# A change to a kernel

A Trainium2 kernel in Tile. Each change is traced through the code before it is run; then its result is given, and at the end why.

## The inputs

From the reference program:

~~~python
D_MODEL = 1024
BATCH = 1
SEQ = 512
DEPTH = 2
HEAD_DIM = 64
ROT_DIM = HEAD_DIM // 4
ROPE_THETA = 500000.0
DIFF_HEADS = 4
DIFF_VDIM = 2 * HEAD_DIM
DIFF_QK_WIDTH = DIFF_HEADS * 2 * HEAD_DIM
DIFF_V_WIDTH = DIFF_HEADS * DIFF_VDIM
DIL_HEADS = 8
DIL_WIDTH = DIL_HEADS * HEAD_DIM
DIL_PATTERNS = ((128, 1), (512, 4), (2048, 16))
RNN_WIDTH = D_MODEL
LRU_BLOCKS = 16
LRU_BLOCK = RNN_WIDTH // LRU_BLOCKS
LRU_C = 8.0
CONV_WIDTH = 4
N_BRANCHES = 3
Q_BLOCK = 128
MEM_TOKENS = 256
XATTN_HEADS = 4
XATTN_HEAD_DIM = D_MODEL // XATTN_HEADS
FFN_HIDDEN = -(-8 * D_MODEL // (3 * 256)) * 256
DEEPNORM_ALPHA = (2 * DEPTH) ** 0.25
DEEPNORM_BETA = (8 * DEPTH) ** -0.25
LN_EPS = 1e-5
IN_SPLITS = (DIFF_QK_WIDTH, DIFF_QK_WIDTH, DIFF_V_WIDTH, RNN_WIDTH, RNN_WIDTH,
             DIL_WIDTH, DIL_WIDTH, DIL_WIDTH, N_BRANCHES * D_MODEL)
IN_WIDTH = sum(IN_SPLITS)
kernel_name = "hybrid_diffattn_rglru_dilated_deepnorm"
_drawn_inputs = setup_inputs
def setup_inputs(seed: int = 0) -> dict:
    key = jax.random.key(seed)
    ks = iter(jax.random.split(key, 32))
    nrm = lambda shape, scale: jax.random.normal(next(ks), shape, jnp.float32) * scale
    L, D = DEPTH, D_MODEL
    u = jax.random.uniform(next(ks), (L, RNN_WIDTH), jnp.float32, minval=0.9, maxval=0.999)
    p = u ** (1.0 / LRU_C)
    lru_lambda = jnp.log(p) - jnp.log1p(-p)
    return {
        "x": nrm((BATCH, SEQ, D), 1.0),
        "mem": nrm((BATCH, MEM_TOKENS, D), 1.0),
        "w_in": nrm((L, D, IN_WIDTH), D ** -0.5),
        "lam_qk": nrm((L, 4, HEAD_DIM), 0.1),
        "diff_subln": 1.0 + nrm((L, DIFF_VDIM), 0.05),
        "conv_w": nrm((L, CONV_WIDTH, RNN_WIDTH), CONV_WIDTH ** -0.5),
        "conv_b": nrm((L, RNN_WIDTH), 0.01),
        "gate_w": nrm((L, 2, LRU_BLOCKS, LRU_BLOCK, LRU_BLOCK), LRU_BLOCK ** -0.5),
        "gate_b": nrm((L, 2, RNN_WIDTH), 0.01),
        "lru_lambda": lru_lambda,
        "w_br_a": nrm((L, DIFF_V_WIDTH, D), DIFF_V_WIDTH ** -0.5),
        "w_br_b": nrm((L, RNN_WIDTH, D), RNN_WIDTH ** -0.5),
        "w_br_c": nrm((L, DIL_WIDTH, D), DIL_WIDTH ** -0.5),
        "w_out": nrm((L, D, D), D ** -0.5 * DEEPNORM_BETA),
        "ln1_g": 1.0 + nrm((L, D), 0.02),
        "ln1_b": nrm((L, D), 0.02),
        "xq": nrm((L, D, D), D ** -0.5),
        "xkv": nrm((L, D, 2 * D), D ** -0.5),
        "xo": nrm((L, D, D), D ** -0.5 * DEEPNORM_BETA),
        "ln2_g": 1.0 + nrm((L, D), 0.02),
        "ln2_b": nrm((L, D), 0.02),
        "w_up": nrm((L, D, 2 * FFN_HIDDEN), D ** -0.5),
        "w_down": nrm((L, FFN_HIDDEN, D), FFN_HIDDEN ** -0.5 * DEEPNORM_BETA),
        "ln3_g": 1.0 + nrm((L, D), 0.02),
        "ln3_b": nrm((L, D), 0.02),
    }
def setup_inputs(seed=0):
    import zlib
    import numpy as np
    out = dict(_drawn_inputs(seed))
    spreads = {}
    factors = {'diff_subln': 5.267, 'conv_b': 6.954, 'gate_b': 64.0}
    for name, (base, spread) in spreads.items():
        noise = np.random.default_rng([zlib.crc32(name.encode()), seed]).standard_normal(out[name].shape)
        drawn = base * np.exp(spread * noise) if base else spread * noise
        out[name] = __import__('jax').numpy.asarray(drawn.astype(out[name].dtype))
    for name, factor in factors.items():
        out[name] = (out[name] * factor).astype(out[name].dtype)
    return out
~~~

## The kernel

This version passes the check below.

~~~python
import math
from contextlib import ExitStack
import numpy as np
import concourse.bass as bass
import concourse.tile as tile
from concourse import mybir
from concourse.masks import make_identity
from concourse._compat import with_exitstack
F32 = mybir.dt.float32
F32R = mybir.dt.float32r
AF = mybir.ActivationFunctionType
ALU = mybir.AluOpType
AX = mybir.AxisListType
P = 128
D = 1024
S = 512
L = 2
MEM = 256
HID = 2816
NT = S // P
KT = D // P
ALPHA = (2 * L) ** 0.25
LN_EPS = 1e-5
COEF = 0.5 / ALPHA
EPS_LN = LN_EPS / (ALPHA * ALPHA)
GROUPS = ((0, 12), (12, 10))
OFF_AQ, OFF_AK, OFF_AV, OFF_RX, OFF_RG, OFF_CQ, OFF_CK, OFF_CV, OFF_GL = (
    0, 512, 1024, 1536, 2560, 3584, 4096, 4608, 5120)
NEG = -1.0e30
NCOLS = 65
class Step:
    def __init__(self, kind, chunks, **kw):
        self.kind = kind
        self.chunks = chunks
        self.act = None
        self.post = None
        self.pre = None
        self.need = ()
        self.pairs = 3
        self.__dict__.update(kw)
def make_program():
    chunks, steps = [], []
    def ch(name, l, k0, nk, c0, nc_):
        chunks.append((name, l, k0, nk, c0, nc_))
        return len(chunks) - 1
    def tile_step(name, l, c0, act, post, n0=0, n1=S, **kw):
        c = ch(name, l, 0, KT, c0, P)
        st = Step("a", [c], act=act, post=post, nk=KT, ncol=P, off=0, n0=n0, n1=n1, **kw)
        steps.append(st)
        return st
    def group(name, l, k0, nk, c0, act, post, pairs, tokens=NT, needs=None, pre=None):
        cs = [ch(name, l, k0 + 2 * k, 2, c0, 512) for k in range(nk // 2)]
        for t in range(tokens):
            st = Step("b", cs, act=act, post=post + (t,), t=t, pairs=pairs)
            if needs:
                st.need = tuple(n.format(t=t) for n in needs)
            if pre and t == 0:
                st.pre = pre
            steps.append(st)
    for l in range(L):
        def a_heads(h0, h1):
            for h in range(h0, h1):
                tile_step("w_in", l, OFF_AQ + P * h, "x", ("rope", l, "A", h, 0), pairs=6)
                tile_step("w_in", l, OFF_AK + P * h, "x", ("rope", l, "A", h, 1), pairs=6)
        if l == 0:
            a_heads(0, 2)
            group("w_in", l, 0, KT, OFF_AV, "x", ("v", l, "A"), 6)
            a_heads(2, 4)
        else:
            group("w_in", l, 0, KT, OFF_AV, "x", ("v", l, "A"), 6,
                  needs=("x%d_3_{t}" % (l - 1),))
            a_heads(0, 4)
        group("w_in", l, 0, KT, OFF_CV, "x", ("v", l, "C"), 6)
        for u in range(4):
            tile_step("w_in", l, OFF_CQ + P * u, "x", ("rope", l, "C", u, 0))
            tile_step("w_in", l, OFF_CK + P * u, "x", ("rope", l, "C", u, 1))
        def branch(name, l, br, need):
            for n in range(0, KT, 2):
                if br == "C" and n == 0:
                    continue
                gates(l, br, n)
                if br == "C" and n == 2:
                    project(name, l, br, 0, need)
                project(name, l, br, n, need)
        def gates(l, br, n):
            for m in (n, n + 1):
                tile_step("w_in", l, OFF_GL + {"A": 0, "B": D, "C": 2 * D}[br] + P * m, "x",
                          ("gate", l, br, m))
        def project(name, l, br, n, need):
            c = ch(name, l, 0, 4, P * n, 2 * P)
            for m in (0, 1):
                st = Step("a", [c], act="o" + br, post=("merge", l, br, n + m), nk=4, ncol=2 * P,
                          off=P * m, n0=0, n1=S, need=(need,))
                steps.append(st)
        branch("w_br_a", l, "A", "oA%d" % l)
        gates(l, "C", 0)
        branch("w_br_c", l, "C", "oC%d" % l)
        for n in range(KT):
            st = tile_step("w_in", l, OFF_RX + P * n, "x", ("rx", l, n))
            if n == 0:
                st.pre = ("gw", l)
            tile_step("w_in", l, OFF_RG + P * n, "x", ("rg", l, n))
        for n in range(KT):
            tile_step("w_in", l, OFF_GL + D + P * n, "x", ("gate", l, "B", n))
        for n in range(KT):
            tile_step("w_br_b", l, P * n, "oB", ("merge", l, "B", n), need=("oB%d" % l,))
        for h in range(2):
            group("w_out", l, 0, KT, 512 * h, "m", ("ln", l, 1, h), 5,
                  pre=("mem", l) if h == 0 else None, needs=("m%d" % l,))
        for kt in range(KT):
            tile_step("xkv", l, P * kt, "mem", ("memk", l, kt), n0=0, n1=MEM, pairs=5)
        group("xkv", l, 0, KT, D, "mem", ("memv", l, 0), 6, tokens=2)
        for kt in range(KT):
            tile_step("xq", l, P * kt, "x", ("xq", l, kt), pairs=5,
                      need=tuple("x%d_1_%d" % (l, t) for t in range(NT)))
        group("xkv", l, 0, KT, D + 512, "mem", ("memv", l, 1), 6, tokens=2)
        for h in range(2):
            group("xo", l, 0, KT, 512 * h, "ox", ("ln", l, 2, h), 6,
                  needs=("ox%d_{t}" % l,))
        for gi, (j0, nj) in enumerate(GROUPS):
            if gi == 0:
                cs = [ch("w_up", l, 0, KT, HID * (i % 2) + P * (i // 2), P) for i in range(4)]
                for hf in range(2):
                    for i in range(4):
                        steps.append(Step(
                            "a", [cs[i]], act="x", nk=KT, ncol=P, off=0,
                            n0=256 * hf, n1=256 * hf + 256, bank="up%d" % i,
                            post=("up", l, i // 2, i % 2) if hf else None, pairs=6,
                            need=("x%d_2_%d" % (l, 2 * hf), "x%d_2_%d" % (l, 2 * hf + 1))))
            for j in range(j0 + (2 if gi == 0 else 0), j0 + nj):
                tile_step("w_up", l, P * j, "x", ("up", l, j, 0), pairs=6)
                tile_step("w_up", l, HID + P * j, "x", ("up", l, j, 1), pairs=6)
            for h in range(2):
                group("w_down", l, j0, nj, 512 * h, "h",
                      ("ln", l, 3, h) if gi else ("acc", l, h), 7)
    return chunks, steps
@with_exitstack
def kernel_body(
    ctx: ExitStack,
    tc: tile.TileContext,
    x_in: bass.AP,
    xT_in: bass.AP,
    memT_in: bass.AP,
    wts: bass.AP,
    cols_in: bass.AP,
    gw_in: bass.AP,
    lam_in: bass.AP,
    lnp_in: bass.AP,
    tabs_in: bass.AP,
    out: bass.AP,
):
    nc = tc.nc
    chunks, steps = make_program()
    NCH = len(chunks)
    cp = ctx.enter_context(tc.tile_pool(name="cp", bufs=1))
    big = ctx.enter_context(tc.tile_pool(name="big", bufs=1))
    psp = ctx.enter_context(tc.tile_pool(name="psp", bufs=1, space=bass.MemoryType.PSUM))
    ctx.enter_context(tc.manual_schedule())
    count = [0]
    def nm(s):
        count[0] += 1
        return "%s_%d" % (s, count[0])
    def a4(s, shape, dt=F32):
        return big.tile([P] + shape, dt, tag="a4", name=nm(s), bufs=38)
    def t2(s, width=S):
        return big.tile([P, width], F32, tag="t2", name=nm(s), bufs=14)
    def small(s):
        return big.tile([P, 16], F32, tag="sm", name=nm(s), bufs=24)
    def bank(s="ps"):
        return psp.tile([P, 512], F32, tag="bank", name=nm(s), bufs=8)
    def f(ap):
        return ap.bitcast(F32)
    V, A, G, T = nc.vector, nc.scalar, nc.gpsimd, nc.tensor
    def const(s, shape):
        return cp.tile([P] + shape, F32, tag=s, name=s)
    x_res = [const("x%d" % t, [D]) for t in range(NT)]
    tabs = const("tabs", [4, S])
    ropeC, ropeS, maskA, maskC = (tabs[:, i, :] for i in range(4))
    ident = const("ident", [P])
    cols = const("cols", [L, NCOLS])
    hb = const("hb", [L, 16])
    sp4 = const("sp4", [L, KT])
    nsp4 = const("nsp4", [L, KT])
    gain = const("gain", [L])
    neglam = const("neglam", [L])
    expo = const("expo", [1])
    def conv_w(l, k, n):
        return cols[:, l, k * 8 + n:k * 8 + n + 1]
    def conv_b(l, n):
        return cols[:, l, 32 + n:33 + n]
    last_use = [0] * NCH
    first_use = [None] * NCH
    for s, st in enumerate(steps):
        for c in st.chunks:
            last_use[c] = s
            if first_use[c] is None:
                first_use[c] = s
    raws, hi, lo = {}, {}, {}
    ptr = {"raw": 0, "split": 0}
    RAW_AHEAD = 3
    def load_raw():
        c = ptr["raw"]
        if c >= NCH:
            return
        raws[c] = a4("raw", [1024])
        nc.sync.dma_start(raws[c], wts[c])
        ptr["raw"] += 1
    def split_chunk(s):
        c = ptr["split"]
        while ptr["raw"] <= c:
            load_raw()
        h, lw, raw = a4("whi", [1024], F32R), a4("wlo", [1024], F32R), raws.pop(c)
        A.copy(h, raw)
        if steps[s].kind == "b" and steps[s].post[0] == "ln":
            G.tensor_tensor(lw, raw, f(h), ALU.subtract)
        else:
            V.tensor_tensor(lw, raw, f(h), ALU.subtract)
        hi[c], lo[c] = h, lw
        ptr["split"] += 1
    def refill(s, pairs, limit):
        n = 0
        while ptr["split"] < NCH and n < limit:
            done = sum(1 for c in hi if last_use[c] <= s)
            if len(hi) - done >= pairs:
                break
            split_chunk(min(s, len(steps) - 1))
            n += 1
        for c in [c for c in hi if last_use[c] <= s]:
            del hi[c], lo[c]
        while ptr["raw"] < min(NCH, ptr["split"] + RAW_AHEAD):
            load_raw()
    acts = {}
    done = {}
    active, queue = [], []
    def mark(k):
        done[k] = done.get(k, 0) + 1
    goals = {}
    for l in range(L):
        goals["oA%d" % l] = goals["oC%d" % l] = 16
        goals["oB%d" % l] = KT
        goals["m%d" % l] = KT
        for t in range(NT):
            goals["ox%d_%d" % (l, t)] = 4
    def met(k):
        return done.get(k, 0) >= goals.get(k, 1)
    def step_side(g):
        try:
            next(g)
            return True
        except StopIteration:
            return False
    def advance():
        for g in list(active):
            if not step_side(g):
                active.remove(g)
        if queue:
            g = queue.pop(0)
            if step_side(g):
                active.append(g)
    def new_act(name, n):
        acts[name] = [(a4(name + "h", [2, S], F32R), a4(name + "l", [2, S], F32R))
                      for _ in range((n + 1) // 2)]
        return acts[name]
    def act_of(name, kt):
        h, lw = acts[name][kt // 2]
        return h[:, kt % 2, :], lw[:, kt % 2, :]
    def attn_a(l, h, i, qk):
        w = (i + 1) * P
        st = small("st")
        pr = [t2("pr"), t2("pr")]
        for c in range(2):
            sc = bank("sc")
            T.matmul(sc[:, :w], qk[64 * c:64 * c + 64, 0, i * P:(i + 1) * P],
                     qk[64 * c:64 * c + 64, 1, :w], start=True, stop=True)
            V.tensor_tensor_reduce(pr[c][:, :w], sc[:, :w], maskA[:, (3 - i) * P:], -0.125, -NEG,
                                   ALU.add, ALU.min, st[:, c:c + 1])
        for c in range(2):
            A.activation(pr[c][:, :w], pr[c][:, :w], AF.Exp, scale=-1.0, bias=st[:, c:c + 1],
                         accum_out=st[:, 2 + c:3 + c])
        V.reciprocal(st[:, 4:6], st[:, 2:4])
        V.tensor_scalar(st[:, 6:7], st[:, 5:6], neglam[:, l:l + 1], None, ALU.mult)
        V.tensor_scalar(pr[0][:, :w], pr[0][:, :w], st[:, 4:5], None, ALU.mult)
        V.scalar_tensor_tensor(pr[0][:, :w], pr[1][:, :w], st[:, 6:7], pr[0][:, :w],
                               ALU.mult, ALU.add)
        yield
        tp = bank("tp")
        for j in range(i + 1):
            T.transpose(tp[:, j * P:(j + 1) * P], pr[0][:, j * P:(j + 1) * P], ident)
        wT = t2("wT")
        A.copy(wT[:, :w], tp[:, :w])
        yield
        o = bank("o")
        for j in range(i + 1):
            T.matmul(o[:, :P], wT[:, j * P:(j + 1) * P], acts["vA"][j][:, h * P:(h + 1) * P],
                     start=(j == 0), stop=(j == i))
        on = t2("on")
        A.activation(on[:, P:2 * P], o[:, :P], AF.Square, scale=1.0 / math.sqrt(P),
                     accum_out=st[:, 7:8])
        V.tensor_scalar(st[:, 8:9], st[:, 7:8], LN_EPS, None, ALU.add)
        G.tensor_tensor(st[:, 9:10], st[:, 8:9], expo, ALU.pow)
        V.tensor_scalar(on[:, :P], o[:, :P], st[:, 9:10], None, ALU.mult)
        yield
        ot = bank("ot")
        T.transpose(ot[:, :P], on[:, :P], ident)
        dh, dl = (a[:, i * P:(i + 1) * P] for a in act_of("oA", h))
        A.activation(dh, ot[:, :P], AF.Copy, scale=gain[:, l:l + 1])
        V.scalar_tensor_tensor(dl, ot[:, :P], gain[:, l:l + 1], f(dh), ALU.mult, ALU.subtract)
        mark("oA%d" % l)
    def attn_c(l, u, i, qk):
        w = (i + 1) * P
        st = small("st")
        pr = [t2("pr"), t2("pr")]
        for c in range(2):
            sc = bank("sc")
            T.matmul(sc[:, :w], qk[64 * c:64 * c + 64, 0, i * P:(i + 1) * P],
                     qk[64 * c:64 * c + 64, 1, :w], start=True, stop=True)
            V.tensor_tensor_reduce(pr[c][:, :w], sc[:, :w], maskC[:, (3 - i) * P:], -0.125, -NEG,
                                   ALU.add, ALU.min, st[:, c:c + 1])
        for c in range(2):
            A.activation(pr[c][:, :w], pr[c][:, :w], AF.Exp, scale=-1.0, bias=st[:, c:c + 1],
                         accum_out=st[:, 2 + c:3 + c])
        V.reciprocal(st[:, 4:6], st[:, 2:4])
        for c in range(2):
            V.tensor_scalar(pr[c][:, :w], pr[c][:, :w], st[:, 4 + c:5 + c], None, ALU.mult)
        yield
        wT = [t2("wT"), t2("wT")]
        for c in range(2):
            tp = bank("tp")
            for j in range(i + 1):
                T.transpose(tp[:, j * P:(j + 1) * P], pr[c][:, j * P:(j + 1) * P], ident)
            A.copy(wT[c][:, :w], tp[:, :w])
        yield
        o = bank("o")
        for c in range(2):
            for j in range(i + 1):
                T.matmul(o[64 * c:64 * c + 64, :P],
                         acts["vC"][j][:, (2 * u + c) * 64:(2 * u + c + 1) * 64],
                         wT[c][:, j * P:(j + 1) * P], start=(j == 0), stop=(j == i))
        dh, dl = (a[:, i * P:(i + 1) * P] for a in act_of("oC", u))
        A.copy(dh, o[:, :P])
        V.tensor_tensor(dl, o[:, :P], f(dh), ALU.subtract)
        mark("oC%d" % l)
    def attn_x(l, h, i, q):
        st = small("st")
        sc = bank("sc")
        for k in range(2):
            T.matmul(sc[:, :MEM], q[:, k, i * P:(i + 1) * P],
                     acts["mk"][h // 2][:, 2 * (h % 2) + k, :], start=(k == 0), stop=(k == 1))
        pr = t2("pr")
        V.tensor_reduce(st[:, 0:1], sc[:, :MEM], axis=AX.X, op=ALU.max)
        V.tensor_scalar(st[:, 1:2], st[:, 0:1], -0.0625, None, ALU.mult)
        A.activation(pr[:, :MEM], sc[:, :MEM], AF.Exp, scale=0.0625, bias=st[:, 1:2],
                     accum_out=st[:, 2:3])
        V.reciprocal(st[:, 3:4], st[:, 2:3])
        V.tensor_scalar(pr[:, :MEM], pr[:, :MEM], st[:, 3:4], None, ALU.mult)
        yield
        tp = bank("tp")
        for j in range(2):
            T.transpose(tp[:, j * P:(j + 1) * P], pr[:, j * P:(j + 1) * P], ident)
        wT = t2("wT")
        A.copy(wT[:, :MEM], tp[:, :MEM])
        yield
        o = bank("o")
        for k in range(2):
            for j in range(2):
                T.matmul(o[:, k * P:(k + 1) * P],
                         acts["mv"][j][:, h * 256 + k * P:h * 256 + (k + 1) * P],
                         wT[:, j * P:(j + 1) * P], start=(j == 0), stop=(j == 1))
        oh, ol = acts["ox"][h]
        ov = o[:, :2 * P].rearrange("p (a b) -> p a b", a=2)
        A.copy(oh[:, :, i * P:(i + 1) * P], ov)
        V.tensor_tensor(ol[:, :, i * P:(i + 1) * P], ov, f(oh[:, :, i * P:(i + 1) * P]),
                        ALU.subtract)
        mark("ox%d_%d" % (l, i))
    lnst, lnp = {}, {}
    def ln_item(l, which, t, waits):
        st, xt = lnst.pop(t), x_res[t]
        gb, bb = lnp["g"], lnp["b"]
        V.bn_aggr(st[:, 12:14], st[:, 0:12])
        V.tensor_scalar(st[:, 14:15], st[:, 13:14], EPS_LN, None, ALU.add)
        G.tensor_tensor(st[:, 15:16], st[:, 14:15], expo, ALU.pow)
        V.scalar_tensor_tensor(xt, xt, st[:, 12:13], gb, ALU.subtract, ALU.mult)
        V.scalar_tensor_tensor(xt, xt, st[:, 15:16], bb, ALU.mult, ALU.add)
        if l == L - 1 and which == 3:
            nc.sync.dma_start(out[t * P:(t + 1) * P, :], xt)
            return
        for _ in range(waits):
            yield
        if t == 0:
            new_act("x", KT)
        for q in range(2):
            tp = bank("tp")
            for k in range(4):
                T.transpose(tp[:, k * P:(k + 1) * P],
                            xt[:, (4 * q + k) * P:(4 * q + k + 1) * P], ident)
            for k in range(2):
                xh, xl = acts["x"][2 * q + k]
                src = tp[:, 2 * k * P:2 * (k + 1) * P].rearrange("p (a b) -> p a b", a=2)
                dh, dl = xh[:, :, t * P:(t + 1) * P], xl[:, :, t * P:(t + 1) * P]
                A.copy(dh, src)
                V.tensor_tensor(dl, src, f(dh), ALU.subtract)
        mark("x%d_%d_%d" % (l, which, t))
    bt = {}
    def b_item(l, n):
        xc = bt.pop(("xc", n))
        yield
        gwt = acts["gw"][n // 4]
        zr, zi = bank("zr"), bank("zi")
        T.matmul(zr, gwt[:, n % 4, 0, :], xc, start=True, stop=True)
        T.matmul(zi, gwt[:, n % 4, 1, :], xc, start=True, stop=True)
        tr, ti, a, m = t2("tr"), t2("ti"), t2("a"), t2("m")
        A.activation(tr, zr, AF.Tanh, scale=0.5, bias=hb[:, l, n:n + 1])
        A.activation(ti, zi, AF.Tanh, scale=0.5, bias=hb[:, l, 8 + n:9 + n])
        A.activation(a, tr, AF.Exp, scale=nsp4[:, l, n:n + 1], bias=nsp4[:, l, n:n + 1])
        A.activation(tr, tr, AF.Tanh, scale=sp4[:, l, n:n + 1], bias=sp4[:, l, n:n + 1])
        A.activation(m, a, AF.Square)
        V.scalar_tensor_tensor(m, m, 1.0, tr, ALU.add, ALU.mult)
        V.scalar_tensor_tensor(ti, ti, 1.0, xc, ALU.add, ALU.mult)
        A.activation(m, m, AF.Sqrt, scale=0.25)
        G.tensor_tensor(ti, ti, m, ALU.mult)
        yield
        V.tensor_tensor_scan(tr, a, ti, 0.0, ALU.mult, ALU.add)
        V.scalar_tensor_tensor(tr, bt.pop(("ge", n)), 0.5, tr, ALU.mult, ALU.mult)
        dh, dl = act_of("oB", n)
        A.copy(dh, tr)
        V.tensor_tensor(dl, tr, f(dh), ALU.subtract)
        mark("oB%d" % l)
    store = {}
    def post_rope(ps, l, br, h, which):
        key = (br, h)
        if which == 0:
            store[key] = a4("qk" + br, [2, S])
        dst = store[key][:, which, :]
        raw, sh = t2("raw"), t2("sh")
        A.copy(raw, ps)
        V.stream_shuffle(sh, ps, [(j + 8) % 16 if j < 16 else j for j in range(32)])
        G.tensor_tensor(raw, raw, ropeC, ALU.mult)
        V.tensor_tensor(sh, sh, ropeS, ALU.mult)
        V.tensor_tensor(dst, raw, sh, ALU.add)
        if which == 1:
            if br == "A":
                if h == 0:
                    new_act("oA", 4)
                make, name = attn_a, "vA"
            else:
                if h == 0:
                    new_act("oC", 4)
                make, name = attn_c, "vC"
            launch = [make(l, h, i, store[key]) for i in range(NT)]
            if br == "A" and done.get("vA%d" % l, 0) < NT:
                store.setdefault("waitA", []).extend(launch)
            else:
                queue.extend(launch)
    def post_v(ps, l, br, t):
        if t == 0:
            acts["v" + br] = []
        if t % 2 == 0:
            store["v"] = a4("v" + br, [2, S])
        d = store["v"][:, t % 2, :]
        acts["v" + br].append(d)
        A.copy(d, ps)
        mark("v%s%d" % (br, l))
        if t == NT - 1 and br == "A":
            queue.extend(store.pop("waitA", []))
    def post_gate(ps, l, br, n):
        if n % 2 == 0:
            store[("g", n // 2)] = a4("g", [2, S])
        A.activation(store[("g", n // 2)][:, n % 2, :], ps, AF.Tanh, scale=0.5)
    def post_merge(ps, l, br, n):
        g = store[("g", n // 2)][:, n % 2, :]
        if br == "A":
            if n % 2 == 0:
                store[("acc", n // 2)] = a4("acc", [2, S])
            V.scalar_tensor_tensor(store[("acc", n // 2)][:, n % 2, :], g, 1.0, ps,
                                   ALU.add, ALU.mult)
            return
        acc = store[("acc", n // 2)][:, n % 2, :]
        V.scalar_tensor_tensor(g, g, 1.0, ps, ALU.add, ALU.mult)
        V.tensor_tensor(acc, acc, g, ALU.add)
        if br == "B":
            if n == 0:
                acts["m"] = []
            if n % 2 == 0:
                acts["m"].append((a4("mh", [2, S], F32R), a4("ml", [2, S], F32R)))
            dh, dl = act_of("m", n)
            A.copy(dh, acc)
            V.tensor_tensor(dl, acc, f(dh), ALU.subtract)
            mark("m%d" % l)
    def post_rx(ps, l, n):
        if n == 0:
            acts["oB"] = []
        if n % 2 == 0:
            acts["oB"].append((a4("bh", [2, S], F32R), a4("bl", [2, S], F32R)))
        xp = t2("xp", S + 4)
        xc = t2("xc")
        V.memset(xp[:, 0:3], 0.0)
        A.copy(xp[:, 3:S + 3], ps)
        V.tensor_scalar(xc, xp[:, 0:S], conv_w(l, 0, n), conv_b(l, n), ALU.mult, ALU.add)
        for k in range(1, 4):
            V.scalar_tensor_tensor(xc, xp[:, k:k + S], conv_w(l, k, n), xc, ALU.mult, ALU.add)
        bt[("xc", n)] = xc
        g = b_item(l, n)
        next(g)
        active.append(g)
    def post_rg(ps, l, n):
        q, ge = t2("gq"), t2("ge")
        A.activation(q, ps, AF.Square)
        V.tensor_scalar(q, q, 0.044715, 1.0, ALU.mult, ALU.add)
        V.tensor_tensor(q, q, ps, ALU.mult)
        A.activation(q, q, AF.Tanh, scale=math.sqrt(2.0 / math.pi))
        V.scalar_tensor_tensor(ge, q, 1.0, ps, ALU.add, ALU.mult)
        bt[("ge", n)] = ge
    def post_ln(ps, l, which, half, t):
        if half == 0:
            lnst[t] = small("ln")
            if t == 0:
                load_lnp(l, which)
        xs = x_res[t][:, half * 512:(half + 1) * 512]
        co = {1: COEF, 2: 1.0 / ALPHA, 3: COEF}[which]
        V.scalar_tensor_tensor(xs, ps, co, xs, ALU.mult, ALU.add)
        V.bn_stats(lnst[t][:, 6 * half:6 * half + 6], xs)
        if half == 1:
            waits = 2 if which == 2 and t == NT - 1 else 1
            g = ln_item(l, which, t, waits)
            if step_side(g):
                active.append(g)
    def load_lnp(l, which):
        for i, k in enumerate("gb"):
            tl = a4("ln" + k, [1024])
            nc.sync.dma_start(tl, lnp_in[l, which - 1, i].partition_broadcast(P))
            lnp[k] = tl
    def post_acc(ps, l, half, t):
        xs = x_res[t][:, half * 512:(half + 1) * 512]
        V.scalar_tensor_tensor(xs, ps, COEF, xs, ALU.mult, ALU.add)
    def post_memk(ps, l, kt):
        if kt == 0:
            acts["mk"] = [a4("mk", [4, MEM]), a4("mk", [4, MEM])]
        A.copy(acts["mk"][kt // 4][:, kt % 4, :], ps[:, :MEM])
    def post_memv(ps, l, half, t):
        if half == 0 and t == 0:
            acts["mv"] = [a4("mv", [1024]), a4("mv", [1024])]
        A.copy(acts["mv"][t][:, 512 * half:512 * half + 512], ps)
        if half == 1 and t == 1:
            queue.extend(store.pop("waitX", []))
    def post_xq(ps, l, kt):
        h = kt // 2
        if kt == 0:
            new_act("ox", KT)
        if kt % 2 == 0:
            store["xq"] = a4("xq", [2, S])
        A.copy(store["xq"][:, kt % 2, :], ps)
        if kt % 2 == 1:
            items = [attn_x(l, h, i, store["xq"]) for i in range(NT)]
            if h < 2:
                queue.extend(items)
            else:
                store.setdefault("waitX", []).extend(items)
                if h == 3:
                    w = store["waitX"]
                    store["waitX"] = [w[k] for k in (0, 4, 1, 5, 2, 6, 3, 7)]
    def post_up(ps, l, j, which):
        if which == 0:
            g = t2("fg")
            A.activation(g, ps, AF.Tanh, scale=0.5)
            V.scalar_tensor_tensor(g, g, 1.0, ps, ALU.add, ALU.mult)
            store["fg", j] = g
            return
        g = store.pop(("fg", j))
        if j in (GROUPS[0][0], GROUPS[1][0]):
            acts["h"] = []
            store["j0"] = j
        if (j - store["j0"]) % 2 == 0:
            acts["h"].append((a4("hh", [2, S], F32R), a4("hl", [2, S], F32R)))
        dh, dl = act_of("h", j - store["j0"])
        V.tensor_tensor(g, g, ps, ALU.mult)
        A.copy(dh, g)
        V.tensor_tensor(dl, g, f(dh), ALU.subtract)
    POST = {"rope": post_rope, "v": post_v, "gate": post_gate, "merge": post_merge, "rx": post_rx,
            "rg": post_rg, "ln": post_ln, "acc": post_acc, "memk": post_memk, "memv": post_memv,
            "xq": post_xq, "up": post_up}
    def split_act(pairs, raws_):
        for (h, lw), r in zip(pairs, raws_):
            A.copy(h, r)
            V.tensor_tensor(lw, r, f(h), ALU.subtract)
    def pre_mem(l):
        rs = []
        acts["mem"] = []
        for q in range(2):
            r = a4("mraw", [4, MEM])
            nc.sync.dma_start(r, memT_in[:, 4 * q:4 * q + 4, :])
            h, lw = a4("mh", [4, MEM], F32R), a4("ml", [4, MEM], F32R)
            A.copy(h, r)
            V.tensor_tensor(lw, r, f(h), ALU.subtract)
            acts["mem"].append((h, lw))
    def pre_gw(l):
        acts["gw"] = []
        for q in range(2):
            g = a4("gw", [4, 2, P])
            nc.sync.dma_start(g, gw_in[l, :, 4 * q:4 * q + 4])
            acts["gw"].append(g)
    PRE = {"mem": pre_mem, "gw": pre_gw}
    banks = {}
    def emit_main(st):
        if st.kind == "a":
            key = getattr(st, "bank", None)
            if key is None:
                ps = bank("ps")
            else:
                if key not in banks:
                    banks[key] = bank("ps")
                ps = banks[key]
                if st.post:
                    del banks[key]
            c = st.chunks[0]
            for kt in range(st.nk):
                if st.act == "mem":
                    mh, ml = acts["mem"][kt // 4]
                    xh, xl = mh[:, kt % 4, :], ml[:, kt % 4, :]
                else:
                    xh, xl = act_of(st.act, kt)
                o = kt * st.ncol + st.off
                wh, wl = hi[c][:, o:o + P], lo[c][:, o:o + P]
                xh, xl = xh[:, st.n0:st.n1], xl[:, st.n0:st.n1]
                pv = ps[:, st.n0:st.n1]
                T.matmul(pv, wh, xh, start=(kt == 0), stop=False)
                T.matmul(pv, wh, xl, start=False, stop=False)
                T.matmul(pv, wl, xh, start=False, stop=(kt == st.nk - 1))
            return ps
        ps = bank("ps")
        n = 2 * len(st.chunks)
        for i in range(n):
            c = st.chunks[i // 2]
            if st.act == "mem":
                mh, ml = acts["mem"][i // 4]
                xh, xl = mh[:, i % 4, :], ml[:, i % 4, :]
            else:
                xh, xl = act_of(st.act, i)
            xh, xl = xh[:, st.t * P:(st.t + 1) * P], xl[:, st.t * P:(st.t + 1) * P]
            o = 512 * (i % 2)
            wh, wl = hi[c][:, o:o + 512], lo[c][:, o:o + 512]
            T.matmul(ps, xh, wh, start=(i == 0), stop=False)
            T.matmul(ps, xh, wl, start=False, stop=False)
            T.matmul(ps, xl, wh, start=False, stop=(i == n - 1))
        return ps
    load_raw()
    xr = []
    for q in range(4):
        r = a4("xr", [2, S])
        nc.sync.dma_start(r, xT_in[:, 2 * q:2 * q + 2, :])
        xr.append(r)
    load_raw()
    nc.sync.dma_start(tabs, tabs_in)
    new_act("x", KT)
    h0, l0, r0 = a4("whi", [1024], F32R), a4("wlo", [1024], F32R), raws.pop(0)
    A.copy(h0, r0)
    V.tensor_tensor(l0, r0, f(h0), ALU.subtract)
    hi[0], lo[0] = h0, l0
    ptr["split"] = 1
    split_act(acts["x"], xr)
    make_identity(nc, ident)
    V.memset(expo, -0.5)
    def setup_params():
        nc.sync.dma_start(cols, cols_in.rearrange("l p c -> p l c"))
        lq = t2("lq")
        nc.sync.dma_start(lq, lam_in.partition_broadcast(P))
        for t in range(NT):
            nc.sync.dma_start(x_res[t], x_in[t * P:(t + 1) * P, :])
        for l in range(L):
            A.activation(hb[:, l, :], cols[:, l, 40:56], AF.Copy, scale=0.5)
            li = 0.8 - 0.6 * math.exp(-0.3 * l)
            V.tensor_scalar(gain[:, l:l + 1], cols[:, l, 64:65], 1.0 - li, None, ALU.mult)
        s1, e, z, acc = small("s1"), small("e"), small("z"), small("acc")
        pr = t2("lp")
        for l in range(L):
            o = l * 256
            V.tensor_tensor(pr[:, o:o + 64], lq[:, o:o + 64], lq[:, o + 64:o + 128], ALU.mult)
            V.tensor_tensor(pr[:, o + 64:o + 128], lq[:, o + 128:o + 192], lq[:, o + 192:o + 256],
                            ALU.mult)
            V.tensor_reduce(s1[:, 2 * l:2 * l + 2],
                            pr[:, o:o + 128].rearrange("p (a b) -> p a b", a=2),
                            axis=AX.X, op=ALU.add)
        A.activation(s1[:, 4:8], s1[:, 0:4], AF.Exp)
        for l in range(L):
            li = 0.8 - 0.6 * math.exp(-0.3 * l)
            V.scalar_tensor_tensor(neglam[:, l:l + 1], s1[:, 5 + 2 * l:6 + 2 * l], -li,
                                   s1[:, 4 + 2 * l:5 + 2 * l], ALU.add, ALU.subtract)
        lam = cols[:, :, 56:64]
        zz, ee, aa = (t.rearrange("p (l n) -> p l n", l=2) for t in (z, e, acc))
        V.tensor_scalar(zz, lam, -1.0, None, ALU.mult)
        V.tensor_tensor(aa, zz, lam, ALU.max)
        A.activation(e, acc, AF.Exp, scale=-1.0)
        V.tensor_scalar(acc, e, 2.0, None, ALU.add)
        V.reciprocal(acc, acc)
        V.tensor_tensor(e, e, acc, ALU.mult)
        V.tensor_tensor(s1, e, e, ALU.mult)
        V.tensor_scalar(acc, s1, 1.0 / 21.0, None, ALU.mult)
        for k in range(9, 0, -1):
            V.scalar_tensor_tensor(acc, acc, 1.0 / (2 * k + 1), s1, ALU.add, ALU.mult)
        V.scalar_tensor_tensor(acc, acc, 1.0, e, ALU.add, ALU.mult)
        V.tensor_scalar(z, z, 0.0, 4.0, ALU.max, ALU.mult)
        fl = sp4.rearrange("p l n -> p (l n)")
        V.scalar_tensor_tensor(fl, acc, 8.0, z, ALU.mult, ALU.add)
        V.tensor_scalar(nsp4.rearrange("p l n -> p (l n)"), fl, -1.0, None, ALU.mult)
    prev = None
    refill(-1, 2, 1)
    for s, st in enumerate(steps):
        if prev is not None and prev[0].post:
            POST[prev[0].post[0]](prev[1], *prev[0].post[1:])
        if s == 1:
            setup_params()
        if st.pre:
            PRE[st.pre[0]](*st.pre[1:])
        advance()
        while not all(met(k) for k in st.need):
            assert active or queue, (s, st.need)
            advance()
        need = max(st.chunks) + 1
        while ptr["split"] < need:
            split_chunk(s)
        prev = (st, emit_main(st))
        refill(s, st.pairs, 2)
    POST[prev[0].post[0]](prev[1], *prev[0].post[1:])
    while active or queue:
        advance()
_INS = ["x_in", "xT_in", "memT_in", "wts", "cols_in", "gw_in", "lam_in", "lnp_in", "tabs_in"]
def _tables():
    pos = np.arange(S, dtype=np.float32)
    half = 8
    inv = np.power(np.float32(500000.0), (-2.0 * np.arange(half, dtype=np.float32) / 16).astype(np.float32))
    ang = (pos[None, :] * inv[:, None].astype(np.float32)).astype(np.float32)
    cos, sin = np.cos(ang), np.sin(ang)
    tabs = np.zeros((P, 4, S), np.float32)
    tabs[:, 0, :] = 1.0
    for b in (0, 64):
        tabs[b:b + 8, 0], tabs[b + 8:b + 16, 0] = cos, cos
        tabs[b:b + 8, 1], tabs[b + 8:b + 16, 1] = -sin, sin
    d = 384 + np.arange(P)[:, None] - np.arange(S)[None, :]
    tabs[:, 2] = np.where(d >= 0, 0.0, NEG)
    c = ((d >= 0) & (d <= 128)).astype(int) + ((d >= 0) & (d % 4 == 0)) + ((d >= 0) & (d % 16 == 0))
    tabs[:, 3] = np.where(c > 0, 8.0 * np.log(np.maximum(c, 1)), NEG)
    return tabs
def _layout(inp):
    inp = {k: np.asarray(v) for k, v in inp.items()}
    chunks, _ = make_program()
    wts = np.empty((len(chunks), P, 1024), np.float32)
    for i, (name, l, k0, nk, c0, ncol) in enumerate(chunks):
        w = inp[name][l][k0 * P:(k0 + nk) * P, c0:c0 + ncol]
        wts[i] = w.reshape(nk, P, ncol).transpose(1, 0, 2).reshape(P, 1024)
    x = inp["x"].reshape(S, D)
    xT = x.T.reshape(KT, P, S).transpose(1, 0, 2)
    memT = inp["mem"].reshape(MEM, D).T.reshape(KT, P, MEM).transpose(1, 0, 2)
    cols = np.zeros((L, P, NCOLS), np.float32)
    gw = np.zeros((L, P, KT, 2, P), np.float32)
    lnp = np.empty((L, 3, 2, D), np.float32)
    for l in range(L):
        for k in range(4):
            cols[l, :, k * 8:(k + 1) * 8] = inp["conv_w"][l, k].reshape(8, P).T
        cols[l, :, 32:40] = inp["conv_b"][l].reshape(8, P).T
        for g in range(2):
            cols[l, :, 40 + 8 * g:48 + 8 * g] = inp["gate_b"][l, g].reshape(8, P).T
            for n in range(16):
                o = 64 * (n % 2)
                gw[l, o:o + 64, n // 2, g, o:o + 64] = inp["gate_w"][l, g, n]
        cols[l, :, 56:64] = inp["lru_lambda"][l].reshape(8, P).T
        cols[l, :, 64] = inp["diff_subln"][l]
        for i in range(3):
            lnp[l, i, 0] = inp["ln%d_g" % (i + 1)][l]
            lnp[l, i, 1] = inp["ln%d_b" % (i + 1)][l]
    return {"x_in": x, "xT_in": xT, "memT_in": memT, "wts": wts, "cols_in": cols, "gw_in": gw,
            "lam_in": inp["lam_qk"].reshape(-1), "lnp_in": lnp, "tabs_in": _tables()}
def kernel(**inputs):
    import concourse.bacc as _bacc
    from concourse.bass_utils import run_bass_kernel_spmd as _run
    laid = _layout(inputs)
    nc = _bacc.Bacc("TRN2", target_bir_lowering=False, num_devices=1)
    arrays, args = {}, []
    for name in _INS:
        a = np.ascontiguousarray(laid[name])
        arrays[f"in_{name}_dram"] = a
        args.append(nc.dram_tensor(f"in_{name}_dram", a.shape, F32, kind="ExternalInput").ap())
    args.append(nc.dram_tensor("out_0_dram", (S, D), F32, kind="ExternalOutput").ap())
    with tile.TileContext(nc) as tc:
        kernel_body(tc, *args)
    r = _run(nc, [arrays], core_ids=[0])
    return np.asarray(r.results[0]["out_0_dram"]).reshape(1, S, D)
~~~

## The check

Each version is built for the chip and then run in the instruction-level simulator with its race detector on. The run must end, and the outputs must be finite and agree with the reference within bounds. A version can fail by a data race, a semaphore race, a deadlock, NaN or inf, wrong values, a read of memory that it has not written, or a refusal by the build. The simulator fills memory that was never written with NaN and refuses most reads of bytes that still belong to an earlier tile. Tile gives a tile its slot at its first write; tiles of one tag take their slots in the order in which the code first writes them, while other ready work may be reordered; a deadlock over slots is found when the kernel is built. The race detector takes semaphore waits and drains, with what follows from them, as order. Queue order serves between TensorE's matmuls and transposes, except in the row-tile case below; on another engine it does not order a compute instruction's write after an earlier compute instruction's read, whatever the distance. It also counts as data races, when nothing orders them, two engines on one PSUM bank and 32-partition quadrant, reads included; two matmuls from different row tiles of one tiling mode into one bank and quadrant; and two Pool instructions in which different Q7 cores both read or both write the same 16 partitions, the cores being counted from each operand's start partition. A wait on an engine's compute instruction covers its earlier compute instructions. Most reads of SBUF or PSUM bytes last written under another tensor's name are refused, padding included.

## Change 1, to the kernel above

~~~diff
--- before.py
+++ after.py
@@ -161,9 +161,9 @@
         count[0] += 1
         return "%s_%d" % (s, count[0])
     def a4(s, shape, dt=F32):
-        return big.tile([P] + shape, dt, tag="a4", name=nm(s), bufs=38)
+        return big.tile([P] + shape, dt, tag="a4", name=nm(s), bufs=34)
     def t2(s, width=S):
-        return big.tile([P, width], F32, tag="t2", name=nm(s), bufs=14)
+        return big.tile([P, width], F32, tag="t2", name=nm(s), bufs=22)
     def small(s):
         return big.tile([P, 16], F32, tag="sm", name=nm(s), bufs=24)
     def bank(s="ps"):
@@ -231,7 +231,7 @@
             load_raw()
     acts = {}
     done = {}
-    active, queue = [], []
+    active, queue, fresh = [], [], []
     def mark(k):
         done[k] = done.get(k, 0) + 1
     goals = {}
@@ -253,10 +253,13 @@
         for g in list(active):
             if not step_side(g):
                 active.remove(g)
-        if queue:
-            g = queue.pop(0)
-            if step_side(g):
-                active.append(g)
+        for _ in range(2 if queue and queue[0][0] == "x" else 1):
+            if queue:
+                g = queue.pop(0)[1]
+                if step_side(g):
+                    active.append(g)
+        active.extend(fresh)
+        fresh.clear()
     def new_act(name, n):
         acts[name] = [(a4(name + "h", [2, S], F32R), a4(name + "l", [2, S], F32R))
                       for _ in range((n + 1) // 2)]
@@ -408,23 +411,38 @@
         zr, zi = bank("zr"), bank("zi")
         T.matmul(zr, gwt[:, n % 4, 0, :], xc, start=True, stop=True)
         T.matmul(zi, gwt[:, n % 4, 1, :], xc, start=True, stop=True)
-        tr, ti, a, m = t2("tr"), t2("ti"), t2("a"), t2("m")
+        tr, ti = t2("tr"), t2("ti")
         A.activation(tr, zr, AF.Tanh, scale=0.5, bias=hb[:, l, n:n + 1])
         A.activation(ti, zi, AF.Tanh, scale=0.5, bias=hb[:, l, 8 + n:9 + n])
+        yield
+        if n % 2 == 0:
+            bt["m"] = a4("m", [2, S])
+        mp = bt["m"]
+        a, m = t2("a"), mp[:, n % 2, :]
         A.activation(a, tr, AF.Exp, scale=nsp4[:, l, n:n + 1], bias=nsp4[:, l, n:n + 1])
         A.activation(tr, tr, AF.Tanh, scale=sp4[:, l, n:n + 1], bias=sp4[:, l, n:n + 1])
         A.activation(m, a, AF.Square)
+        V.scalar_tensor_tensor(ti, ti, 1.0, xc, ALU.add, ALU.mult)
+        yield
         V.scalar_tensor_tensor(m, m, 1.0, tr, ALU.add, ALU.mult)
-        V.scalar_tensor_tensor(ti, ti, 1.0, xc, ALU.add, ALU.mult)
-        A.activation(m, m, AF.Sqrt, scale=0.25)
-        G.tensor_tensor(ti, ti, m, ALU.mult)
-        yield
-        V.tensor_tensor_scan(tr, a, ti, 0.0, ALU.mult, ALU.add)
-        V.scalar_tensor_tensor(tr, bt.pop(("ge", n)), 0.5, tr, ALU.mult, ALU.mult)
-        dh, dl = act_of("oB", n)
-        A.copy(dh, tr)
-        V.tensor_tensor(dl, tr, f(dh), ALU.subtract)
-        mark("oB%d" % l)
+        bt[("s", n)] = (a, ti, m)
+        if n % 2 == 0:
+            return
+        yield
+        A.activation(mp, mp, AF.Sqrt, scale=0.25)
+        yield
+        for k in (n - 1, n):
+            a, ti, m = bt[("s", k)]
+            G.tensor_tensor(ti, ti, m, ALU.mult)
+        yield
+        for k in (n - 1, n):
+            a, ti, m = bt.pop(("s", k))
+            V.tensor_tensor_scan(m, a, ti, 0.0, ALU.mult, ALU.add)
+            V.scalar_tensor_tensor(m, bt.pop(("ge", k)), 0.5, m, ALU.mult, ALU.mult)
+            dh, dl = act_of("oB", k)
+            A.copy(dh, m)
+            V.tensor_tensor(dl, m, f(dh), ALU.subtract)
+            mark("oB%d" % l)
     store = {}
     def post_rope(ps, l, br, h, which):
         key = (br, h)
@@ -446,7 +464,7 @@
                 if h == 0:
                     new_act("oC", 4)
                 make, name = attn_c, "vC"
-            launch = [make(l, h, i, store[key]) for i in range(NT)]
+            launch = [(br, make(l, h, i, store[key])) for i in range(NT)]
             if br == "A" and done.get("vA%d" % l, 0) < NT:
                 store.setdefault("waitA", []).extend(launch)
             else:
@@ -491,17 +509,15 @@
             acts["oB"] = []
         if n % 2 == 0:
             acts["oB"].append((a4("bh", [2, S], F32R), a4("bl", [2, S], F32R)))
-        xp = t2("xp", S + 4)
         xc = t2("xc")
-        V.memset(xp[:, 0:3], 0.0)
-        A.copy(xp[:, 3:S + 3], ps)
-        V.tensor_scalar(xc, xp[:, 0:S], conv_w(l, 0, n), conv_b(l, n), ALU.mult, ALU.add)
-        for k in range(1, 4):
-            V.scalar_tensor_tensor(xc, xp[:, k:k + S], conv_w(l, k, n), xc, ALU.mult, ALU.add)
+        V.tensor_scalar(xc, ps, conv_w(l, 3, n), conv_b(l, n), ALU.mult, ALU.add)
+        for k in range(2, -1, -1):
+            V.scalar_tensor_tensor(xc[:, 3 - k:], ps[:, :S - 3 + k], conv_w(l, k, n), xc[:, 3 - k:],
+                                   ALU.mult, ALU.add)
         bt[("xc", n)] = xc
         g = b_item(l, n)
         next(g)
-        active.append(g)
+        fresh.append(g)
     def post_rg(ps, l, n):
         q, ge = t2("gq"), t2("ge")
         A.activation(q, ps, AF.Square)
@@ -523,7 +539,7 @@
             waits = 2 if which == 2 and t == NT - 1 else 1
             g = ln_item(l, which, t, waits)
             if step_side(g):
-                active.append(g)
+                fresh.append(g)
     def load_lnp(l, which):
         for i, k in enumerate("gb"):
             tl = a4("ln" + k, [1024])
@@ -541,6 +557,7 @@
             acts["mv"] = [a4("mv", [1024]), a4("mv", [1024])]
         A.copy(acts["mv"][t][:, 512 * half:512 * half + 512], ps)
         if half == 1 and t == 1:
+            mark("vx%d" % l)
             queue.extend(store.pop("waitX", []))
     def post_xq(ps, l, kt):
         h = kt // 2
@@ -550,14 +567,11 @@
             store["xq"] = a4("xq", [2, S])
         A.copy(store["xq"][:, kt % 2, :], ps)
         if kt % 2 == 1:
-            items = [attn_x(l, h, i, store["xq"]) for i in range(NT)]
-            if h < 2:
+            items = [("x", attn_x(l, h, i, store["xq"])) for i in range(NT)]
+            if h < 2 or "vx%d" % l in done:
                 queue.extend(items)
             else:
                 store.setdefault("waitX", []).extend(items)
-                if h == 3:
-                    w = store["waitX"]
-                    store["waitX"] = [w[k] for k in (0, 4, 1, 5, 2, 6, 3, 7)]
     def post_up(ps, l, j, which):
         if which == 0:
             g = t2("fg")
@@ -704,6 +718,8 @@
     prev = None
     refill(-1, 2, 1)
     for s, st in enumerate(steps):
+        if s:
+            refill(s - 1, steps[s - 1].pairs, 2)
         if prev is not None and prev[0].post:
             POST[prev[0].post[0]](prev[1], *prev[0].post[1:])
         if s == 1:
@@ -712,15 +728,14 @@
             PRE[st.pre[0]](*st.pre[1:])
         advance()
         while not all(met(k) for k in st.need):
-            assert active or queue, (s, st.need)
+            assert active or queue or fresh, (s, st.need)
             advance()
         need = max(st.chunks) + 1
         while ptr["split"] < need:
             split_chunk(s)
         prev = (st, emit_main(st))
-        refill(s, st.pairs, 2)
     POST[prev[0].post[0]](prev[1], *prev[0].post[1:])
-    while active or queue:
+    while active or queue or fresh:
         advance()
 _INS = ["x_in", "xT_in", "memT_in", "wts", "cols_in", "gw_in", "lam_in", "lnp_in", "tabs_in"]
 def _tables():
~~~

### Trace

1. Hunks in order.
   - `a4` goes from `bufs=38` to 34 (4 KiB each); `t2` from 14 to 22.
   - A `fresh` list is added, with queue entries as tuples. `advance` starts up to two "x" items and then appends `fresh`.
   - `b_item` is cut into more stages. `m` moves to a pair tile in `a4`, and the Sqrt covers the pair.
   - `launch` holds tuples.
   - `post_rx` reads PSUM directly, without `xp`.
   - `post_ln` appends to `fresh`.
   - `post_memv` marks `vx`; `post_xq` drops the reordering.
   - `refill` moves to the loop head with `s - 1`; the assert and the tail loop include `fresh`.

2. SBUF space. `a4` falls 16 KiB (152 to 136). `t2` was 14 slots sized by `xp` (516 floats, 2064 B, about 28 KiB) and becomes 22 × 2048 B = 44 KiB. The sum does not grow by more than padding, so space closes.

3. Moved `refill`. Before: `emit_main(s)`, `refill(s, ...)`, then the next trip's POST. After: `emit_main(s)`, next trip `refill(s - 1, steps[s - 1].pairs, 2)`, then POST. The emitted order is the same; only the final refill after the last step disappears, and by then no chunk is left to use.

4. Convolution. `xc = w3*ps + b`, then k=2: `xc[:, 1:]` with `ps[:, :511]`; k=1: `xc[:, 2:]` with `ps[:, :510]`; k=0: `xc[:, 3:]` with `ps[:, :509]`. These are taps x[t-1], x[t-2], x[t-3] with zeros before the start. VectorE may read PSUM, with one PSUM tensor per instruction, so the operands are legal. Values match.

5. `b_item`. Let rx n be step 2n. Its POST is at trip 2n+1, stage 1 at 2n+2, stage 2 at 2n+3, stage 3 at 2n+4. For odd n: Sqrt at 2n+5, G multiply at 2n+6, scan at 2n+7. Is `bt["m"]` replaced too early? Pair 0 takes it at trips 3 and 5, and pair 1 replaces it at 7; `mp` is local, so it closes. Both halves get `AF.Square` before the pair Sqrt. `ge` of n+1 is made at trip 2n+4, before the scan. The `t2` peak is about 14 of 22.

6. Queue tuples. Every `extend` carries tuples and `pop(0)[1]` takes the generator. `waitX` is queued after both second-half `mv` copies. Items for `h < 2` read only columns 0 to 511, already written. `ox` goals of 4 are reached in the new order through the `while not all(met...)` loop. Each item's PSUM banks are read within the stage that writes them, so eight banks serve.

7. LN delay. `ln_item` uses `gb`/`bb` before its first yield, in POST itself, so the later `load_lnp` cannot replace them. The consumers of `x` wait for `x%d_%d_%d` marks, so one extra trip is absorbed.

8. Now the `a4` count against 34. Does branch B fit? At trip 21: weights 3 pairs + 3 raws = 9, x 8, acc 4, oB 8, g 3, m 1 = 33. It fits.

9. w_out, second half, trip of t=2, when `new_act("x")` is written: 5 pairs + 3 raws = 13, m 8, mem 4, ln gain and bias 2, x 8 = 35, one over. Is it a cycle? The `m` tiles are released by the t=3 matmuls. Those need only split weights and free banks, and the TensorE instructions in front of them do not need the blocked x tile. So that excess can wait and resolve; it is not a finding by itself.

10. FFN group 0. x is 4 pairs × 2 = 8 tiles, kept because group 1's `tile_step("w_up", ...)` still reads "x". `h` for `(0, 12)` is 6 pairs × 2 = 12 tiles. w_down for nj=12 has 6 chunks per half, each a `whi` and a `wlo`, read by all four token steps.

11. The end of the up steps, with `pairs=6` and `RAW_AHEAD = 3`. Call the w_down chunks D1..D6.
   - Trip of up(11,0): refill holds up(11,0), up(11,1), D1–D4 = 12, raws 3, x 8, h 10 = 33. POST of up(10,1) writes `hh` and `hl`, 35. up(11,0)'s matmuls do not need `hl`, so they release 2. It resolves.
   - Trip of up(11,1): D5 is split. Up(11,1) and D1–D4 make 10, raws 3, x 8, h 12 = 33; `whi` 34; `wlo` must wait for up(11,1)'s matmuls, which need nothing of it. It resolves. The refill then loads raw up to D8.
   - Trip of the first w_down step: `refill` has 5 pairs not done, under 6, so it splits D6. Live tiles are D1–D5 = 10, raws D6, D7, D8 = 3, x 8, h 12 = 33. `A.copy(h, raw)` takes slot 34. `V.tensor_tensor(lw, raw, f(h), ALU.subtract)` needs a 35th.

12. Can any of the 34 be released before that `wlo`? Raw D6 is read by this same instruction. Raws D7 and D8 are read by splits whose `a4` writes come later in tag order. `whi` D6 and D1–D5 are used by w_down t=0..3, and each step needs `wl` of D6 to finish its group. The h tiles are read until the second half's t=3. The x tiles are read by group 1 after w_down. Every release lies behind the blocked write.

13. Could raws D7 and D8 be deferred? `while ptr["raw"] < min(NCH, ptr["split"] + RAW_AHEAD)` ran before D6's split, and tiles of one tag are first written in code order, so they hold slots. With 38 slots the same point needed 35, and the later w_down peak (7 pairs, 17 + 12 + 8 = 37) also fitted.

14. Weighing: arithmetic, convolution and moved order hold; the `a4` cut does not. The shortage is a cycle on every schedule, in layer 0's first w_down, and is found at build. The forecast is a deadlock over slots.

Verdict before the run: it deadlocks (chance of passing: 5 in 100).

### Result

The version deadlocked.

~~~text
DeadlockException: Deadlock detected!
Tile wlo_1278_6957 (needed by I-6959, InstTensorTensor from kernel.py::217) is waiting for a slot of tag 'a4' of pool 'big' (bufs=34); all of that tag's slots are held by hh_1171_6204, hh_1189_6340, hh_1209_6478, hh_1229_6616, hh_1249_6754, hh_1269_6892, hl_1172_6205, hl_1190_6341, hl_1210_6479, hl_1230_6617, hl_1250_6755, hl_1270_6893, raw_1263_6856, raw_1268_6890, raw_1274_6926, whi_1252_6784, whi_1257_6818, whi_1261_6852, whi_1266_6886, whi_1272_6922, whi_1277_6956, wlo_1253_6785, wlo_1258_6819, wlo_1262_6853, wlo_1267_6887, wlo_1273_6923, xh_1130_5873, xh_1132_5875, xh_1134_5877, xh_1136_5 [cut]
If the tiles on a line above must be live at the same time, raise bufs= for their tag or give some of them another tag.
  line 797, in kernel: with tile.TileContext(nc) as tc:
~~~

## Trying a fix

Steps 11 to 13 found this: `wlo_1278_6957` is the 35th `a4` tile against bufs=34, beside `whi_1277_6956`, three raws, `hh`/`hl` and the `xh` tiles. The list is cut after `xh_1136_5`. A repair must supply 37 slots for the later w_down peak, within the same space.

~~~diff
--- before.py
+++ after.py
@@ -162,7 +162,7 @@
         return "%s_%d" % (s, count[0])
     def a4(s, shape, dt=F32):
-        return big.tile([P] + shape, dt, tag="a4", name=nm(s), bufs=34)
+        return big.tile([P] + shape, dt, tag="a4", name=nm(s), bufs=37)
     def t2(s, width=S):
-        return big.tile([P, width], F32, tag="t2", name=nm(s), bufs=22)
+        return big.tile([P, width], F32, tag="t2", name=nm(s), bufs=16)
     def small(s):
         return big.tile([P, 16], F32, tag="sm", name=nm(s), bufs=24)
~~~

Group 0 of w_down peaks at 14 split tiles, 3 raws, 12 h and 8 x, which is 37. Group 1 peaks at 17 + 10 + 8 + 2, again 37. Space stays at 180 KiB for the two tags. The new risk is `t2` at 16: branch B needs about 14, reached when `post_rx` writes `xc` just before a pair's scan, so two slots remain. A fault behind the first is still possible, but passing is likely. Chance of passing: 86 in 100.

The patched version passed the check.

The run confirms that 37 and 16 slots let the build finish and the values agree; the patched version was not run on a chip. The patch cures the shortage and gives up six of the added `t2` slots. "must supply 37 slots" is too strong: the blocked write needed a 35th, and 37 is the count at `pairs=7`. No run tried 35 or 36, nor smaller `pairs` in the `w_down` group.

## Why change 1 failed

All tiles of one tag share its slots, and a first write waits until one is released. The wait is fatal when every release comes after the blocked write. Here the `w_down` steps that would free weights and h need that very `wlo`, and group 1 reads x after them. The rule is that of the check and of `bufs` in `a4`. Before the change, 38 slots covered the 35 that the same split lines wanted.

On a chip. The build stops while the instructions are being ordered, so no program exists and nothing reaches a chip.

The trace in hindsight. The forecast was right. Step 12 decided it: no held tile can be released before the blocked `wlo`. Steps 10, 11 and 13 supplied the counts that it rests on. The result also settles open doubts. The build got past step 9's point, where 35 were wanted of 34, and past both temporary waits in step 11, because `hl_1270` and `wlo_1273` received slots. It was not a space refusal, as step 2 held. In the patched version 37 slots cover step 9's 35.

To carry over. When a change cuts `bufs` of a tag shared by weights, prefetched raws and activations, count the live tiles at each phase change, including the tile being written, and ask whether any holder can be released before that write.
